# A change to a kernel

A Trainium2 kernel in Tile. Each change is traced through the code before it is run; then its result is given, and at the end why.

## The inputs

From the reference program:

~~~python
D_MODEL = 2048
BATCH = 1
SEQ = 256
DEPTH = 2
N_MIXERS = 3
ROPE_THETA = 500000.0
ROPE_FRACTION = 4
Q_BLOCK = 128
NORM_EPS = 1e-6
ADA_CHUNKS = 6
FFN_HIDDEN = -(-8 * D_MODEL // (3 * 256)) * 256
DA_HEADS = D_MODEL // 128
DA_QK_DIM = 64
DA_V_DIM = 2 * DA_QK_DIM
DA_Q_COLS = DA_HEADS * 2 * DA_QK_DIM
DA_IN = 2 * DA_Q_COLS + DA_HEADS * DA_V_DIM
SSD_INNER = 2 * D_MODEL
SSD_HEAD_DIM = 64
SSD_HEADS = SSD_INNER // SSD_HEAD_DIM
SSD_GROUPS = 8
SSD_HPG = SSD_HEADS // SSD_GROUPS
SSD_STATE = 128
SSD_CONV = 4
SSD_CHUNK = 128
SSD_CONV_DIM = SSD_INNER + 2 * SSD_GROUPS * SSD_STATE
SSD_IN = SSD_INNER + SSD_CONV_DIM + SSD_HEADS
SA_HEADS = D_MODEL // 128
SA_KV_HEADS = 4
SA_HEAD_DIM = 128
SA_REP = SA_HEADS // SA_KV_HEADS
IDX_HEADS = 16
IDX_DIM = 64
TOPK_MAX = 256
SA_IN = SA_HEADS * SA_HEAD_DIM + 2 * SA_KV_HEADS * SA_HEAD_DIM + IDX_HEADS * IDX_DIM + IDX_DIM + IDX_HEADS
kernel_name = 'hybrid_diffattn_ssd_dsa_block'
~~~

The reference program's inputs, by name, type and shape:

~~~text
x: float32 [1, 256, 2048]
c: float32 [1, 2048]
positions: int32 [1, 256]
norm1_g: float32 [2, 2048]
norm2_g: float32 [2, 2048]
ada_w: float32 [2, 2048, 12288]
ada_b: float32 [2, 12288]
ffn_w_gate_up: float32 [2, 2048, 11264]
ffn_w_down: float32 [2, 5632, 2048]
da_w_in: float32 [1, 2048, 6144]
da_w_out: float32 [1, 2048, 2048]
da_q_norm_g: float32 [1, 64]
da_k_norm_g: float32 [1, 64]
da_lambda_q1: float32 [1, 64]
da_lambda_k1: float32 [1, 64]
da_lambda_q2: float32 [1, 64]
da_lambda_k2: float32 [1, 64]
da_subln_g: float32 [1, 128]
ssd_w_in: float32 [1, 2048, 10304]
ssd_conv_w: float32 [1, 4, 6144]
ssd_conv_b: float32 [1, 6144]
ssd_dt_bias: float32 [1, 64]
ssd_a_log: float32 [1, 64]
ssd_d_skip: float32 [1, 64]
ssd_norm_g: float32 [1, 4096]
ssd_w_out: float32 [1, 4096, 2048]
sa_w_in: float32 [0, 2048, 4176]
sa_w_out: float32 [0, 2048, 2048]
sa_q_norm_g: float32 [0, 128]
sa_k_norm_g: float32 [0, 128]
sa_idx_k_norm_g: float32 [0, 64]
~~~

## The kernel

This version passes the check below. Parts that the changes do not touch are left out, as marked.

~~~python
import math
from collections import deque
from contextlib import ExitStack
import concourse.bass as bass
import concourse.tile as tile
from concourse import mybir
from concourse.bass_isa import ReduceOp
from concourse.masks import make_identity
from concourse._compat import with_exitstack
F32 = mybir.dt.float32
F32R = mybir.dt.float32r
BF16 = mybir.dt.bfloat16
I32 = mybir.dt.int32
AF = mybir.ActivationFunctionType
ALU = mybir.AluOpType
AX = mybir.AxisListType
PSUM = bass.MemoryType.PSUM
D = 2048
T = 256
F = 5632
EPS = 1e-6
NEG = -1.0e30
INV_FREQ = [1.0, 0.1939227432012558, 0.03760603070259094, 0.007292664609849453,
            0.0014142135623842478, 0.00027424818836152554, 5.3182957344688475e-05,
            1.0313385246263351e-05]
LAMBDA_INIT = 0.8 - 0.6 * math.exp(-0.3 * 0)
RAW_BUFS = 7
W_BUFS = 4
RIPE = 1
PACE = 2
N_EARLY = 6
EPI = 2
METER = 2000.0
def two_pi_parts():
    r = 2.0 * math.pi
    c1 = math.floor(r * 512.0) / 512.0
    r -= c1
    c2 = math.floor(r * 2.0 ** 21) / 2.0 ** 21
    r -= c2
    c3 = math.floor(r * 2.0 ** 33) / 2.0 ** 33
    return c1, c2, c3, r - c3
@with_exitstack
def block_kernel(ctx: ExitStack, tc: tile.TileContext, x, c, positions, norm1_g, norm2_g, ada_w, ada_b,
# ... lines 44 to 49 left out
        def __init__(self, engine, key, cost):
            self.engine, self.key, self.cost = engine, key, cost
        def __getattr__(self, name):
            fn = getattr(self.engine, name)
            def issue(dst, *a, **k):
                load[self.key] += self.cost(dst, a, k)
                return fn(dst, *a, **k)
            return issue
    def columns(ap):
        n = 1
        for d in ap.shape[1:]:
            n *= d
        return n
    pe = Metered(pe, "pe", lambda d, a, k: columns(d) * (0.42 if a and a[0].dtype == F32R else 0.84) + 3)
    dve = Metered(dve, "dve", lambda d, a, k: columns(d) * 1.04 + 65)
    const = ctx.enter_context(tc.tile_pool(name="const", bufs=1))
    rawp = ctx.enter_context(tc.tile_pool(name="rawp", bufs=RAW_BUFS))
    wp = ctx.enter_context(tc.tile_pool(name="wp", bufs=W_BUFS))
    actp = ctx.enter_context(tc.tile_pool(name="actp", bufs=8))
    rowp = ctx.enter_context(tc.tile_pool(name="rowp", bufs=1))
    t2 = ctx.enter_context(tc.tile_pool(name="t2", bufs=4))
    sm = ctx.enter_context(tc.tile_pool(name="sm", bufs=16))
    psum = ctx.enter_context(tc.tile_pool(name="psum", bufs=4, space=PSUM))
    ctx.enter_context(tc.manual_schedule())
    def bank(tag):
        return psum.tile([128, 512], F32, tag=tag, name=tag, bufs={"mm": 4, "wk": 3, "po": 1}[tag])
    def tmp(name="tmp"):
        return t2.tile([128, 512], F32, tag="t2", name=name)
    def small(n, name="sm"):
        return sm.tile([128, 8], F32, tag="sm", name=name)[:, :n]
    def bcast(ap1, n):
        return bass.AP(tensor=ap1.tensor, offset=ap1.offset, ap=[[0, 128], [1, n]])
# ... lines 82 to 87 left out
    ada = {"rate": 0.0, "acc": 0.0}
    free = {"wk": 3, "po": 1, "epi": EPI, "e0": 3, "e1": 1, "on": 1}
    def take(what, n=1):
        while free[what] < n:
            yield
        free[what] -= n
    def give(what, n=1):
        free[what] += n
# ... lines 96 to 98 left out
    def step_all():
        for g in list(active):
            if next(g, StopIteration) is StopIteration:
                active.remove(g)
        gap["n"] -= 1
        if pending and gap["n"] <= 0 and pending[0][0]():
            _, g, n = pending.popleft()
            gap["n"] = n
            if next(g, StopIteration) is not StopIteration:
                active.append(g)
    def room():
        if not ada.get("metered"):
            return True
        if max(load["dve"] + 1200.0 * len(ripe), load["dma"]) > load["pe"] + ada["metered"]:
            return False
        return True
    def tick():
        while ripe and ripe[0][0] <= 0:
            ripe.popleft()[1]()
        for r in ripe:
            r[0] -= 1
        ada["acc"] = min(ada["acc"] + ada["rate"], 4.0)
        for k in ("dve", "dma"):
            load[k] = max(load[k], load["pe"] - 4000.0)
        while ada["acc"] >= 1.0 and jobs and room():
            jobs.popleft()()
            ada["acc"] -= 1.0
# ... lines 126 to 128 left out
    def flush_jobs():
        while jobs or ripe:
            while ripe:
                ripe.popleft()[1]()
            if jobs:
                jobs.popleft()()
    def flush_steps():
        while active or pending:
            step_all()
    def step_until(gen):
        while gen in active:
            step_all()
    def pop():
        kind, fn = fifo.popleft()
        if kind == "c":
            fn()
            return
        if waiting["u"] <= 1:
            low_parts()
        done = fn()
        waiting[kind] -= 1 if done is None else done
        if kind == "u":
            tick()
    def flush():
        low_parts()
        while fifo:
            pop()
    def call(fn):
        fifo.append(("c", fn))
    def split_unit(w, row, col, n, p=wp):
        raw = rawp.tile([128, 2, 512], F32, tag="raw", name="raw")
        load["dma"] += 1460.0
        sp.dma_start(raw[:, :, :n], w[row:row + 256, col:col + n].rearrange("(a p) n -> p a n", p=128))
        wh = p.tile([128, 2, 512], F32R, tag="wh", name="wh", bufs=W_BUFS)
        wl = p.tile([128, 2, 512], F32R, tag="wl", name="wl", bufs=W_BUFS)
        act.copy(wh[:, :, :n], raw[:, :, :n])
        low_parts()
        lagging.append(lambda: dve.tensor_tensor(wl[:, :, :n], raw[:, :, :n], wh[:, :, :n].bitcast(F32),
                                                 op=ALU.subtract))
        return wh, wl
    def low_parts():
        while lagging:
            lagging.pop(0)()
    def push_unit(w, row, col, n, mm):
        while waiting["u"] >= limit["u"]:
            pop()
        u = split_unit(w, row, col, n)
        waiting["u"] += 1
        fifo.append(("u", lambda: mm(u)))
    def push_raw(w, row, col, fn):
        while waiting["a"] >= limit["a"]:
            pop()
        raw = rawp.tile([128, 2, 512], F32, tag="raw", name="raw")
        load["dma"] += 1460.0
        sp.dma_start(raw, w[row:row + 256, col:col + 512].rearrange("(a p) n -> p a n", p=128))
        waiting["a"] += 1
        fifo.append(("a", lambda: fn(raw)))
    def products(ps, hl, half, w, n, first, last):
        h, l = hl
        wh, wl = w
        for a in range(2):
            k = 2 * half + a
            pe.matmul(ps[:, :n], h[:, k, :], wh[:, a, :n], start=first and a == 0, stop=False)
            pe.matmul(ps[:, :n], h[:, k, :], wl[:, a, :n], start=False, stop=False)
            pe.matmul(ps[:, :n], l[:, k, :], wh[:, a, :n], start=False, stop=last and a == 1)
    class Banks:
        def __init__(self, tags=("mm", "mm")):
            self.tags = tags
            self.b = None
        def __call__(self):
            if self.b is None:
                self.b = [bank(t) for t in self.tags]
            return self.b
    tail = []
    def push_k4(bk, hq, w, row, col, n, first, last, keep=False):
        def run(u, half):
            def block(b):
                products(bk()[b], hq()[b], half, u, n, first and half == 0, last and half == 1)
            if keep:
                tail.append(block)
                return 0
            for b in range(2):
                block(b)
            return 1
        for half in range(2):
            push_unit(w, row + half * 256, col, n, lambda u, half=half: run(u, half))
    def split_act(src):
        h = actp.tile([128, 4, 128], F32R, tag="ah", name="ah")
        l = actp.tile([128, 4, 128], F32R, tag="al", name="al")
        act.copy(h, src)
        dve.tensor_tensor(l, src, h.bitcast(F32), op=ALU.subtract)
        return h, l
    ident = const.tile([128, 128], F32, name="ident")
    make_identity(nc, ident)
    class Columns:
        def __init__(self, groups):
            self.groups = groups
            self.st = rawp.tile([128, 8, 128], F32, tag="raw", name="stage")
            for i, (_, aps) in enumerate(groups):
                r = 0
                for a in aps:
                    pool.dma_start(self.st[r:r + a.shape[0], i, :], a)
                    r += a.shape[0]
        def finish(self, i):
            t = self.groups[i][0]
            n = t.shape[1]
            ps = bank("wk")
            pe.transpose(ps[:, :n], self.st[:n, i, :], ident[:n, :n])
            dve.tensor_copy(t, ps[:, :n])
    gcols = const.tile([128, 65], F32, name="gcols")
    bias_cols = [const.tile([128, 64], F32, name=f"bias{l}") for l in range(2)]
    bias_rows = ada_b.rearrange("l (v k p) -> l v k p", v=6, p=128)
    crows = rowp.tile([16, 128], F32, tag="acc", name="crows", bufs=2)
# ... lines 242 to 247 left out
    ps = bank("wk")
    pe.transpose(ps[:, :16], crows, ident[:16, :16])
    cT = const.tile([128, 16], F32, name="cT")
    act.activation(cT, ps[:, :16], AF.Silu)
    xt = [const.tile([128, D], F32, name=f"x_{b}") for b in range(2)]
    xq = [[xt[b][:, q * 512:(q + 1) * 512] for q in range(4)] for b in range(2)]
    ones = const.tile([128, 1], F32, name="ones")
    pool.memset(ones, 1.0)
    neghalf = const.tile([128, 16], F32, name="neghalf")
    pool.memset(neghalf, -0.5)
    c32 = const.tile([128, 1], F32, name="c32")
# ... lines 259 to 262 left out
    subc = const.tile([128, 1], F32, name="subc")
    def rstd_of(ss, n, count, name):
        v = small(n, name)
        pool.tensor_scalar(v, ss, 1.0 / count, EPS, op0=ALU.mult, op1=ALU.add)
        pool.tensor_tensor(v, v, neghalf[:, :n], op=ALU.pow)
        return v
    ssq = [[const.tile([128, 4], F32, name=f"ssq_{l}_{b}") for b in range(2)] for l in range(2)]
    def square_sum(src, dst):
        j = tmp("junk")
        act.activation(j, src, AF.Square, accum_out=dst)
    mods = {}
    def ada_job(layer, vec, finish, gate=False):
        st = {}
        last = 16 if gate else 15
        def unit(hf, k):
            def run():
                col = vec * D + hf * 1024
                raw = rawp.tile([128, 2, 512], F32, tag="raw", name="raw")
                rv = raw.rearrange("p a n -> p (a n)")
                load["dma"] += 1460.0
                if k == 16:
                    sp.dma_start(rv, bcast(ada_b[layer, col:col + 1024], 1024))
                else:
                    sp.dma_start(rv, ada_w[layer, k * 128:(k + 1) * 128, col:col + 1024])
                def use():
                    if k == 0:
                        st["acc"] = rowp.tile([128, 1024], F32, tag="acc", name="acc", bufs=2)
                        dve.tensor_scalar(st["acc"], rv, cT[:, 0:1], None, op0=ALU.mult)
                    else:
                        acc = st["acc"]
                        dve.scalar_tensor_tensor(acc, rv, 1.0 / 128.0 if k == 16 else cT[:, k:k + 1], acc,
                                                 op0=ALU.mult, op1=ALU.add)
                    if k == last:
                        acc = st["acc"]
                        ripe.append([1, lambda: finish(acc, hf)])
                ripe.append([RIPE, use])
            return run
        for hf in range(2):
            for k in range(last + 1):
                jobs.append(unit(hf, k))
    def to_cols(acc, finish):
        def steps():
            yield from take("wk")
            ps = bank("wk")
            for k in range(8):
                pe.matmul(ps[:, k:k + 1], acc[:, k * 128:(k + 1) * 128], ones, start=True, stop=True)
            yield
            finish(ps[:, :8])
            give("wk")
        active.append(steps())
    def fin_shift(key, bias):
        t = mods["T", key] = const.tile([128, 16], F32, name=f"sh{key}")
        def f(acc, hf):
            sl = slice(8 * hf, 8 * hf + 8)
            to_cols(acc, lambda ps: dve.tensor_tensor(t[:, sl], ps, bias[:, sl], op=ALU.add))
        return f
    def fin_scale(key, bias, g):
        t = mods["S", key] = const.tile([128, 16], F32, name=f"sc{key}")
        def f(acc, hf):
            sl = slice(8 * hf, 8 * hf + 8)
            def finish(ps):
                dve.tensor_tensor(t[:, sl], ps, bias[:, sl], op=ALU.add)
                dve.scalar_tensor_tensor(t[:, sl], t[:, sl], 1.0, g[:, sl], op0=ALU.add, op1=ALU.mult)
            to_cols(acc, finish)
        return f
    def fin_gate(key):
        def f(acc, hf):
            if hf == 0:
                mods["G", key] = rowp.tile([128, D], F32, tag="gate", name="gate")
            for i in range(2):
                o = hf * 1024 + i * 512
                pool.partition_all_reduce(mods["G", key][:, o:o + 512], acc[:, i * 512:(i + 1) * 512], 128,
                                          ReduceOp.add)
        return f
    class Norm:
        def __init__(self, par, S, Tm):
            self.par, self.S, self.Tm = par, S, Tm
            self.ps, self.r = {}, {}
            self.h = {q: [None, None] for q in range(4)}
        def rstd(self, b):
            s = small(1, "ssum")
            dve.tensor_reduce(s, ssq[self.par][b], axis=AX.X, op=ALU.add)
            self.r[b] = rstd_of(s, 1, D, "rstd")
        def start(self, b, q, tag="wk", on_dve=False):
            xn = tmp("xn")
            if on_dve:
                dve.tensor_scalar(xn, xq[b][q], self.r[b], None, op0=ALU.mult)
            else:
                act.mul(xn, xq[b][q], self.r[b])
            self.transposes(b, q, xn, tag)
        def transposes(self, b, q, xn, tag="wk"):
            ps = bank(tag)
            for i in range(4):
                pe.transpose(ps[:, i * 128:(i + 1) * 128], xn[:, i * 128:(i + 1) * 128], ident)
            self.ps[b, q] = ps
        def finish(self, b, q, on_act=False):
            ps = self.ps.pop((b, q))
            hm = tmp("hm")
            hm3 = hm.rearrange("p (k t) -> p k t", k=4)
            if on_act:
                h = actp.tile([128, 4, 128], F32R, tag="ah", name="ah")
                l = actp.tile([128, 4, 128], F32R, tag="al", name="al")
                for i in range(4):
                    k = 4 * q + i
                    act.activation(h[:, i, :], ps[:, i * 128:(i + 1) * 128], AF.Identity,
                                   bias=self.Tm[:, k:k + 1], scale=self.S[:, k:k + 1])
            for i in range(4):
                k = 4 * q + i
                dve.tensor_scalar(hm[:, i * 128:(i + 1) * 128], ps[:, i * 128:(i + 1) * 128],
                                  self.S[:, k:k + 1], self.Tm[:, k:k + 1], op0=ALU.mult, op1=ALU.add)
            if on_act:
                dve.tensor_tensor(l, hm3, h.bitcast(F32), op=ALU.subtract)
                self.h[q][b] = (h, l)
            else:
                self.h[q][b] = split_act(hm3)
        def push(self, w, col, n, bk, after=None):
            for q in range(4):
                push_k4(bk, lambda q=q: self.h[q], w, q * 512, col, n, q == 0, q == 3)
                if after and q == 1:
                    call(after)
    def cross(resid, norm, w, col, n, bk, xp, leave):
        xs = [split_unit(w, u * 256, col, n, xp) for u in range(4)]
        def first(b, q):
            for i in range(2):
                products(bk()[b], norm.h[q][b], i, xs[2 * q + i], n, q == 0 and i == 0, False)
        flush()
        for t in tail:
            t(0)
        resid(0)
        norm.rstd(0)
        for t in tail:
            t(1)
        waiting["u"] -= len(tail)
        tail.clear()
        norm.start(0, 0, on_dve=True)
        norm.start(0, 1)
        norm.finish(0, 0, True)
        first(0, 0)
        resid(1)
        norm.rstd(1)
        norm.finish(0, 1)
        norm.start(1, 0, on_dve=True)
        first(0, 1)
        norm.start(1, 1, "po")
        norm.finish(1, 0, True)
        norm.finish(1, 1)
        norm.start(0, 2)
        first(1, 0)
        first(1, 1)
        norm.start(1, 2)
        leave()
        for q in (2, 3):
            for b in range(2):
                norm.finish(b, q)
            if q == 2:
                norm.start(0, 3)
                norm.start(1, 3, "po")
            push_k4(bk, lambda q=q: norm.h[q], w, q * 512, col, n, False, q == 3)
    def residual(ps, b, ch, gate, par, final=False):
        t = tmp("res")
        dve.tensor_tensor(t, ps, gate[:, ch * 512:(ch + 1) * 512], op=ALU.mult)
        dve.tensor_tensor(xq[b][ch], xq[b][ch], t, op=ALU.add)
        if final:
            sp.dma_start(out[0, b * 128:(b + 1) * 128, ch * 512:(ch + 1) * 512], xq[b][ch])
        else:
            square_sum(xq[b][ch], ssq[par][b][:, ch:ch + 1])
    def residuals(bk, ch, key, par, final=False, blocks=(0, 1)):
        for b in blocks:
            residual(bk()[b], b, ch, mods["G", key], par, final)
    ph = ExitStack()
    dc = ph.enter_context(tc.tile_pool(name="dc", bufs=1))
    op_ = ph.enter_context(tc.tile_pool(name="op", bufs=8))
    pha = ExitStack()
    dp = pha.enter_context(tc.tile_pool(name="dp", bufs=1))
    cT32 = dp.tile([128, 512], F32, tag="on", name="cT32", bufs=1).rearrange("p (k m) -> p k m", m=32)
    dve.tensor_copy(cT32, cT[:, :, None].to_broadcast([128, 16, 32]))
    posi = dc.tile([128, 2], I32, name="posi")
    pool.dma_start(posi, positions.rearrange("o (b t) -> t (o b)", t=128))
    gbs, gcol = {}, {}
    for nm, g in (("q", q_g), ("k", k_g)):
        gbs[nm] = dc.tile([128, 16], F32, name=f"gb{nm}")
        pool.dma_start(gbs[nm], bcast(g[0], 16))
        gcol[nm] = dc.tile([128, 1], F32, name=f"gc{nm}")
        for cc in range(2):
            pool.dma_start(gcol[nm][64 * cc:64 * cc + 64, :], g[0].rearrange("(d o) -> d o", o=1))
    lv = cols0.st[:, 4:6, :].rearrange("p a (i d) -> p (a i) d", d=64)
    for i, v in enumerate((lq1, lk1, lq2, lk2)):
        pool.dma_start(lv[:, i, :], bcast(v[0], 64))
    ls = dc.tile([128, 2], F32, name="ls")
    def rotary_tables():
        posf = dc.tile([128, 2], F32, name="posf")
        dve.tensor_copy(posf, posi)
        ang = dc.tile([128, 2, 8], F32, name="ang")
        for i in range(8):
            dve.tensor_scalar(ang[:, :, i], posf, INV_FREQ[i], None, op0=ALU.mult)
        lm = tmp("lm")[:, :128].rearrange("p (i d) -> p i d", i=2)
        dve.tensor_tensor(lm, lv[:, 0:4:2, :], lv[:, 1:4:2, :], op=ALU.mult)
        dve.tensor_reduce(ls, lm, axis=AX.X, op=ALU.add)
# ... lines 461 to 463 left out
        for name, off in (("sin", 0.0), ("cos", 0.25)):
            t = dc.tile([128, 2, 8], F32, name=name)
            kk = dc.tile([128, 2, 8], F32, name=name + "k")
            kh = dc.tile([128, 2, 8], F32, name=name + "h")
# ... lines 468 to 471 left out
            dve.tensor_scalar(kh, kh, -1.5 * 2.0 ** 35, None, op0=ALU.add)
            dve.tensor_tensor(kk, kk, kh, op=ALU.subtract)
            yield
            src = ang
# ... lines 476 to 490 left out
        yield
        dve.tensor_tensor(nlam, ls[:, 1:2], ls[:, 0:1], op=ALU.subtract)
        dve.tensor_scalar(nlam, nlam, -LAMBDA_INIT, None, op0=ALU.add)
        for nm, sc in (("q", 0.125), ("k", 1.0)):
            gb, gc = gbs[nm], gcol[nm]
            A = dc.tile([128, 2, 16], F32, name=f"A{nm}")
            Bt = dc.tile([128, 2, 16], F32, name=f"B{nm}")
# ... lines 498 to 511 left out
    nlam = dc.tile([128, 1], F32, name="nlam")
    negm = dc.tile([128, 128], BF16, name="negm")
# ... lines 514 to 516 left out
    identb = dc.tile([128, 128], BF16, name="identb")
    dve.tensor_copy(identb, ident)
    S0 = const.tile([128, 16], F32, name="S0")
    T0 = const.tile([128, 16], F32, name="T0")
    norm_a = Norm(0, S0, T0)
    hT = norm_a.h
    def push_mods(q, item):
        sl = slice(4 * q, 4 * q + 4)
        for vec in range(2):
            st = {}
            def use(raw, u, st=st, vec=vec):
                if u == 0:
                    st["ps"] = bank(("po", "wk")[vec])
                for a in range(2):
                    k = 2 * u + a
                    g = k % 4
                    pe.matmul(st["ps"][32 * g:32 * g + 32, :], cT32[:, k, :], raw[:, a, :], start=(k < 4),
                              stop=(k >= 12), tile_position=(0, 32 * g), skip_group_check=True)
                if u == 7:
                    st["sb"] = tmp("adasb")
                    act.copy(st["sb"], st["ps"])
            def finish(st=st, vec=vec):
                ps2 = bank("wk")
                for i in range(4):
                    pe.matmul(ps2[:, i:i + 1], st["sb"][:, i * 128:(i + 1) * 128], c32, start=True, stop=True)
                t = S0 if vec else T0
                dve.tensor_tensor(t[:, sl], ps2[:, :4], b_cols[0, vec][:, sl], op=ALU.add)
                if vec:
                    dve.scalar_tensor_tensor(t[:, sl], t[:, sl], 1.0, n1c[0][:, sl], op0=ALU.add, op1=ALU.mult)
            for u in range(8):
                item(8 * vec + u)
                push_raw(ada_w[0], u * 256, vec * D + q * 512, lambda raw, u=u, use=use: use(raw, u))
                if u == 2 and vec == 1:
                    call(shift_finish)
                if u == 5 and vec == 1:
                    call(lambda: [norm_a.transposes(b, q, xns[b, q]) for b in range(2)])
            if vec == 0:
                shift_finish = finish
        return finish
    oT = [[] for _ in range(4)]
    wi = da_in[0]
# ... lines 558 to 561 left out
    def epilogue(nm, dst, n, src):
# ... lines 563 to 582 left out
        for b in range(2):
            rt = dp.tile([128, 8, 16], F32, tag="rt", name="rt", bufs=2)
# ... lines 585 to 595 left out
        for b in range(2):
# ... lines 597 to 601 left out
            act.activation(dst[:, :, b * 128:(b + 1) * 128], ps.rearrange("p (h t) -> p h t", h=4),
                           AF.Copy, scale=gcol[nm])
            give("wk")
        give("epi")
        ready[n] = dst
    def complete(n, src, in_psum):
        hg, i = keys[n]
        nm = ("q", "k", "v")[i]
        def ahead():
            return hg >= 2 and (begun, ended)[i == 2][hg - 2] < 3
        if in_psum:
            while ahead():
                step_all()
            if i < 2:
                tiles = []
                for b in range(2):
                    t = dp.tile([128, 512], F32, tag="qn", name="qn", bufs=2)
                    act.copy(t, src[b])
                    tiles.append(t)
                src = tiles
        def steps(src=src):
            while ahead():
                yield
            if i == 2:
                v = dp.tile([128, 2, 512], F32, tag="v", name="v", bufs=2)
                for b in range(2):
                    act.copy(v[:, b, :], src[b])
                ready[n] = v
            else:
                dst = dp.tile([128, 4, 256], F32, tag=f"{nm}T", name=f"{nm}T", bufs=2)
                yield from epilogue(nm, dst, n, src)
# ... lines 633 to 638 left out
    def attend(hg, qb, heads):
# ... lines 640 to 645 left out
        for i, h in enumerate(heads):
            for cc in range(2):
                r = slice(64 * cc, 64 * cc + 64)
                o = s3[cc][:, i, :]
                pe.matmul(o, qT[r, h, qb * 128:(qb + 1) * 128], kT[r, h, :nk], start=True, stop=False)
                pe.matmul(o[:, nk - 128:], identb, negm, start=False, stop=True)
        yield from take("e0")
        yield from take("e1")
# ... lines 654 to 658 left out
        for cc in range(2):
            m, n = mx[:, 4 * cc:4 * cc + nh], sums[:, 4 * cc:4 * cc + nh]
            dve.tensor_reduce(m, s3[cc], axis=AX.X, op=ALU.max, negate=True)
            ex = dp.tile([128, 512], F32, tag=f"e{cc}", name=f"e{cc}", bufs=(3, 1)[cc])
            ex = ex.rearrange("p (h k) -> p h k", h=nh)
            for i in range(nh):
                act.activation(ex[:, i, :], s3[cc][:, i, :], AF.Exp, bias=m[:, i:i + 1], accum_out=n[:, i:i + 1])
            e.append(ex)
        give("wk", 2)
# ... lines 668 to 680 left out
        ps = bank("wk")
# ... lines 682 to 686 left out
        a = e[0]
        act.copy(a, p3)
        give("wk")
        yield
# ... lines 691 to 693 left out
        if heads[0] == 0:
            yield from take("po")
            pos[hg, qb] = bank("po")
        while (hg, qb) not in pos:
            yield
        po = pos[hg, qb]
        for i, h in enumerate(heads):
            for kb in range(qb + 1):
                pe.matmul(po[:, h * 128:(h + 1) * 128], a[:, i, kb * 128:(kb + 1) * 128],
                          v[:, kb, h * 128:(h + 1) * 128], start=(kb == 0), stop=(kb == qb))
        give("e0")
# ... lines 705 to 711 left out
        for h in range(4):
            hs = slice(h * 128, (h + 1) * 128)
            act.activation(sq[:, hs], po[:, hs], AF.Square, accum_out=ss[:, h:h + 1])
        on = dp.tile([128, 512], F32, tag="on", name="on", bufs=1)
        act.copy(on, po)
        give("po")
        yield
        pool.tensor_tensor(ss, ss, r0, op=ALU.mult)
# ... lines 720 to 728 left out
        ps = bank("wk")
# ... lines 730 to 734 left out
        oh = op_.tile([128, 4, 128], F32R, tag="oh", name="oh")
        ol = op_.tile([128, 4, 128], F32R, tag="ol", name="ol")
        act.activation(oh, ps3, AF.Copy, scale=subc)
        dve.scalar_tensor_tensor(ol, ps3, subc, oh.bitcast(F32), op0=ALU.mult, op1=ALU.subtract)
        give("wk")
        oT[hg].append((oh, ol))
    for hg in range(4):
        for qb, heads in ((0, (0, 1, 2, 3)), (1, (0, 1)), (1, (2, 3))):
            pending.append((lambda hg=hg: index[hg, 0] in ready and index[hg, 1] in ready,
                            attend(hg, qb, heads), PACE))
    def push_early(n, q, half):
# ... lines 746 to 749 left out
        def run(u):
            for b in range(2):
                products(bk()[b], hT[q][b], half, u, 512, half == 0, half == 1)
        push_unit(wi, q * 512 + half * 256, i * D + hg * 512, 512, run)
        if half == 1:
            def collect():
                if q == 0:
                    tg = ("oh", "ol")[n % 2]
                    part[n] = [op_.tile([128, 4, 128], F32, tag=tg, name=f"part{tg}")
                               .rearrange("p a n -> p (a n)") for b in range(2)]
                for b in range(2):
                    if q == 0:
                        act.copy(part[n][b], bk()[b])
                    else:
                        dve.tensor_tensor(part[n][b], part[n][b], bk()[b], op=ALU.add)
                if q == 3:
                    complete(n, part[n], False)
            call(collect)
    ada_job(0, 3, fin_shift("f0", b_cols[0, 3]))
    ada_job(0, 4, fin_scale("f0", b_cols[0, 4], n2c[0]))
    ada_job(0, 2, fin_gate("m0"), gate=True)
    xns = {}
    e0s = [dp.tile([128, 512], F32, tag="e0", name="e0", bufs=3) for b in range(2)]
    e1s = [dp.tile([128, 512], F32, tag=t, name=t, bufs=n) for t, n in (("e0", 3), ("e1", 1))]
    vs = dp.tile([128, 2, 512], F32, tag="v", name="v", bufs=2)
    vs = [vs[:, b, :] for b in range(2)]
    def first_item(i):
# ... lines 777 to 779 left out
        elif i == 7:
            def small_columns():
                for k in range(3):
                    cols0.finish(k)
                dve.tensor_scalar(subc, gcols[:, 64:65], 1.0 - LAMBDA_INIT, None, op0=ALU.mult)
            call(small_columns)
        elif i in (6, 9):
            b = i // 9
            def squares():
                for q in range(4):
                    square_sum(xq[b][q], ssq[0][b][:, q:q + 1])
                norm_a.rstd(b)
            call(squares)
        elif i == 11:
            def normed():
                for q in range(4):
                    for b in range(2):
                        t = xns[b, q] = (tmp("xn") if q == 0 else (e0s, e1s, vs)[q - 1][b])
                        act.mul(t, xq[b][q], norm_a.r[b])
            call(normed)
    LAG = 7
# ... lines 801 to 803 left out
    def item(i, q):
        if q == 0:
            first_item(i)
            return
        if i == (1 if q == 1 else 2):
            call(scale_finish[q - 1])
        if i == (2 if q == 1 else 4):
            call(lambda: [norm_a.finish(b, q - 1) for b in range(2)])
        p = 16 * (q - 1) + i
        if p == 3:
            flush()
        if p == 4 or i == LAG and q > 1:
            todo.extend((n, q - 1, half) for n in range(n_early) for half in range(2))
            span[:] = p, 16 * q + LAG - 1
        while todo and len(todo) * (span[1] - span[0]) > 2 * n_early * (span[1] - p):
            push_early(*todo.popleft())
    for q in range(4):
        if q == 1:
            call(lambda: active.append(rotary_tables()))
            call(lambda: ada.update(rate=2.0, metered=METER))
        scale_finish[q] = push_mods(q, lambda i, q=q: item(i, q))
    call(scale_finish[3])
    call(lambda: [norm_a.finish(b, 3) for b in range(2)])
    while todo:
        push_early(*todo.popleft())
    call(lambda: ada.update(rate=2.0))
    for n in range(n_early):
        for half in range(2):
            push_early(n, 3, half)
    for n in range(n_early, 12):
        hg, i = keys[n]
        bk = Banks()
        norm_a.push(wi, i * D + hg * 512, 512, bk)
        call(lambda n=n, bk=bk: complete(n, bk(), True))
    wo = da_out[0]
    bks = [Banks(t) for t in (("mm", "mm"), ("mm", "mm"), ("wk", "wk"), ("wk", "po"))]
    for ch in (0, 1):
        for g in range(3):
            push_k4(bks[ch], lambda g=g: oT[g], wo, g * 512, ch * 512, 512, g == 0, False)
    call(flush_steps)
    for ch in (0, 1):
        push_k4(bks[ch], lambda: oT[3], wo, 3 * 512, ch * 512, 512, False, True)
    for ch in (2, 3):
        for g in range(4):
            push_k4(bks[ch], lambda g=g: oT[g], wo, g * 512, ch * 512, 512, g == 0, g == 3, ch == 3 and g >= 2)
            if (ch, g) == (2, 2):
                call(flush_jobs)
            if g == 3 and ch == 2 or ch == 3 and g < 2:
                call(lambda i=(0, 1, 2)[(g + 1) % 4]: residuals(bks[i], i, "m0", 1))
    pha.close()
    phx = ExitStack()
    xp = phx.enter_context(tc.tile_pool(name="xp0", bufs=1))
    def leave_da():
        phx.close()
        ph.close()
    def dump(end):
        flush()
        for b in range(2):
            for t in tail:
                t(b)
            end["resid"](b)
        end["leave"]()
        for b in range(2):
            sp.dma_start(out[0, b * 128:(b + 1) * 128, :], xt[b])
    end = {"resid": lambda b: residuals(bks[3], 3, "m0", 1, blocks=(b,)), "xp": xp, "leave": leave_da}
    if upto == "da":
        dump(end)
        return
    def ffn(layer, end, first_jobs, final):
        key = f"f{layer}"
        st = {}
        top, low = ExitStack(), ExitStack()
        wgu, wdn = ffn_gu[layer], ffn_dn[layer]
        norm = Norm(1, mods["S", key], mods["T", key])
        def enter():
            end["leave"]()
            if layer == 0:
                ssd_consts()
            st["low"] = low.enter_context(tc.tile_pool(name=f"low{layer}", bufs=1))
            st["top"] = top.enter_context(tc.tile_pool(name=f"top{layer}", bufs=1))
            first_jobs()
            ada.update(rate=len(jobs) / 164, metered=0)
        aT = []
        def gate_done(bk, sg):
            for b in range(2):
                s = tmp("sg")
                act.activation(s, bk()[b], AF.Silu)
                sg.append(s)
        def up_done(j, bk, sg):
            for b in range(2):
                dve.tensor_tensor(sg[b], sg[b], bk()[b], op=ALU.mult)
            def rest():
                yield
                at = []
                for b in range(2):
                    ps = bank("wk")
                    for i in range(4):
                        pe.transpose(ps[:, i * 128:(i + 1) * 128], sg[b][:, i * 128:(i + 1) * 128], ident)
                    t = st["top" if j < 6 else "low"].tile([128, 4, 128], F32, name=f"aT_{j}_{b}")
                    act.copy(t, ps.rearrange("p (k t) -> p k t", k=4))
                    at.append(t)
                aT.append(at)
            active.append(rest())
        hl = {}
        def split(j):
            hl[j] = [split_act(aT[j][b]) for b in range(2)]
        for j in range(11):
            sg = []
            bk = Banks()
            if j == 0:
                cross(end["resid"], norm, wgu, 0, 512, bk, end["xp"], enter)
            else:
                norm.push(wgu, j * 512, 512, bk)
            call(lambda bk=bk, sg=sg: gate_done(bk, sg))
            bk = Banks()
            norm.push(wgu, F + j * 512, 512, bk, (lambda: split(0)) if j == 10 else None)
            call(lambda j=j, bk=bk, sg=sg: up_done(j, bk, sg))
            if layer == 0 and j in (2, 4):
                call(ssd_load if j == 2 else ssd_finish)
        nxt = {}
        def down():
            flush_jobs()
            ada_job(layer, 5, fin_gate(key), gate=True)
            ada["rate"] = 34 / 72
        def free_top():
            top.close()
            if not final:
                phx = ExitStack()
                nxt["xp"] = phx.enter_context(tc.tile_pool(name=f"xp{layer + 1}", bufs=1))
                nxt["leave"] = lambda: (phx.close(), low.close())
        call(down)
        bks = [Banks(t) for t in (("mm", "mm"), ("mm", "mm"), ("wk", "wk"), ("wk", "po"))]
        order = [(j, ch) for j in range(9) for ch in range(4)]
        order += [(j, ch) for j in (9, 10) for ch in range(3)] + [(9, 3), (10, 3)]
        for j, ch in order:
            if (j, ch) == (0, 2):
                call(flush_steps)
            push_k4(bks[ch], lambda j=j: hl[j], wdn, j * 512, ch * 512, 512, j == 0, j == 10, j >= 9 and ch == 3)
            if ch == 0 and j < 10:
                call(lambda j=j: split(j + 1))
            if (j, ch) == (6, 0):
                call(free_top)
            if j == 10 and ch < 3:
                if ch == 0:
                    call(flush_jobs)
                call(lambda ch=ch: residuals(bks[ch], ch, key, 0, final))
        nxt["resid"] = lambda b: residuals(bks[3], 3, key, 0, final, blocks=(b,))
        if final:
            flush()
# ... lines 953 to 958 left out
    H = {}
    def ssd_consts():
        const2 = ctx.enter_context(tc.tile_pool(name="const2", bufs=1))
        for nm, n in (("cw0", 96), ("cw1", 96), ("cb", 80), ("dsk", 64), ("aneg", 64), ("dtb", 64)):
            H[nm] = const2.tile([128, n], F32, name=nm)
    def ssd_load():
        cwv = conv_w[0].rearrange("w (k p) -> (w k) p", p=128)
        H["cols"] = Columns([(H["cw0"], [cwv[0:96]]), (H["cw1"], [cwv[96:192]]),
                             (H["cb"], [conv_b[0].rearrange("(k p) -> k p", p=128),
                                        ssd_ng[0].rearrange("(k p) -> k p", p=128)])])
        for nm, v in (("dsk", d_skip), ("aneg", a_log), ("dtb", dt_bias)):
            act.dma_start(H[nm], bcast(v[0], 64))
    def ssd_finish():
        for i in range(3):
            H["cols"].finish(i)
        act.activation(H["aneg"], H["aneg"], AF.Exp)
        dve.tensor_scalar(H["aneg"], H["aneg"], -1.0, None, op0=ALU.mult)
    def jobs0():
        ada_job(1, 0, fin_shift("m1", b_cols[1, 0]))
        ada_job(1, 1, fin_scale("m1", b_cols[1, 1], n1c[1]))
        ada_job(1, 3, fin_shift("f1", b_cols[1, 3]))
    end = ffn(0, end, jobs0, False)
    if upto == "ffn0":
        dump(end)
        return
    ph, phd, phb = ExitStack(), ExitStack(), ExitStack()
    S = {}
    norm = Norm(0, mods["S", "m1"], mods["T", "m1"])
    acd = tc.dram_tile([64, 256], F32, name="acd")
    ada_f1 = fin_scale("f1", b_cols[1, 4], n2c[1])
    def enter():
        end["leave"]()
        sc_ = ph.enter_context(tc.tile_pool(name="sc", bufs=1))
        for g in range(8):
            S["yT", g] = sc_.tile([128, 2, 4, 128], F32, name=f"yT{g}")
        sd = phd.enter_context(tc.tile_pool(name="sd", bufs=1))
        S["cb"] = sd.tile([128, 8, 384], F32, name="cb")
        for nm in ("dt", "acum"):
            S[nm] = sd.tile([128, 2, 64], F32, name=nm)
        for nm in ("toend", "eac1"):
            S[nm] = sd.tile([128, 64], F32, name=nm)
        bp = S["bp"] = phb.enter_context(tc.tile_pool(name="bp", bufs=1))
        S["all1"] = bp.tile([128, 128], F32, name="all1")
        pool.memset(S["all1"], 1.0)
        tri = S["tri"] = bp.tile([128, 128], F32, name="tri")
# ... lines 1004 to 1006 left out
        S["bc"] = bp.tile([128, 16, 256], F32, name="bc")
        ada_job(1, 4, ada_f1)
        ada_job(1, 2, fin_gate("m1"), gate=True)
        ada["rate"] = len(jobs) / 180
    def tap(j, ct):
        t = H[f"cw{j // 2}"]
        i = (j % 2) * 48 + ct
        return t[:, i:i + 1]
    def conv(ps, dst, ct):
        act.activation(dst, ps, AF.Identity, bias=H["cb"][:, ct:ct + 1], scale=tap(3, ct))
        for j in range(3):
            s = 3 - j
            dve.scalar_tensor_tensor(dst[:, s:], ps[:, :256 - s], tap(j, ct), dst[:, s:],
                                     op0=ALU.mult, op1=ALU.add)
    def conv_tiles(banks, n, dst, cts):
        for b in range(2):
            act.copy(dst[:, :, b * 128:(b + 1) * 128], banks[b][:, :n * 128].rearrange("p (k c) -> p k c", k=n))
        yield
        for p in range(0, n, 2):
# ... lines 1026 to 1036 left out
    def start(gen):
        if next(gen, StopIteration) is not StopIteration:
            active.append(gen)
        return gen
    def step_sizes(ps):
        bp, dt, acum = S["bp"], S["dt"], S["acum"]
        xr, e, z, z2, s = [bp.tile([128, 2, 64], F32, name=f"dt_{i}") for i in range(5)]
# ... lines 1044 to 1063 left out
        ps = bank("wk")
        for b in range(2):
            pe.matmul(ps[:, b * 64:(b + 1) * 64], S["tri"], z[:, b, :], start=True, stop=True)
        pe.matmul(ps[:, 128:192], S["all1"], z[:, 0, :], start=True, stop=True)
        dve.tensor_copy(acum, ps[:, 0:128].rearrange("p (b h) -> p b h", b=2))
        dve.tensor_tensor(S["toend"], ps[:, 128:192], acum[:, 0, :], op=ALU.subtract)
        yield
        act.activation(S["toend"], S["toend"], AF.Exp)
        act.activation(S["eac1"], acum[:, 1, :], AF.Exp)
        ps = bank("wk")
        for b in range(2):
            pe.transpose(ps[0:64, b * 128:(b + 1) * 128], acum[:, b, :], ident)
        at = bp.tile([64, 256], F32, name="at")
# ... lines 1077 to 1079 left out
    def state_products():
        bc, cb, tri = S["bc"], S["cb"], S["tri"]
        for g in range(8):
            ps = bank("wk")
            pe.matmul(ps[:, 0:256], bc[:, g, 0:128], bc[:, 8 + g, :], start=True, stop=True)
            pe.matmul(ps[:, 256:384], bc[:, g, 128:256], bc[:, 8 + g, 128:256], start=True, stop=True)
            dve.tensor_tensor(cb[:, g, 0:128], ps[:, 0:128], tri, op=ALU.mult)
            act.copy(cb[:, g, 128:256], ps[:, 128:256])
            dve.tensor_tensor(cb[:, g, 256:384], ps[:, 256:384], tri, op=ALU.mult)
            if g % 2:
                yield
    def hb(ap):
        return ap[:, :, None].to_broadcast([128, 8, 64])
    def h3(ap):
        return ap.rearrange("p (h d) -> p h d", d=64)
    def x_steps(g, banks):
        gp, h0 = S["gp"], 8 * g
        xc = gp.tile([128, 4, 256], F32, tag="xc", name="xc")
        yield from conv_tiles(banks, 4, xc, 4 * g)
        while g and yg[g - 1] in active:
            yield
        xdt = S["xdt", g] = gp.tile([128, 2, 512], F32, tag="xdt", name="xdt")
        xsd = S["xsd", g] = gp.tile([128, 2, 512], F32, tag="xsd", name="xsd")
# ... lines 1103 to 1109 left out
    def load_decay(g):
        abc = S["abc", g] = S["gp"].tile([128, 8, 256], F32, tag="abc", name="abc")
        sp.dma_start(abc, bass.AP(tensor=acd.tensor, offset=acd.offset + 8 * g * 256,
                                  ap=[[0, 128], [256, 8], [1, 256]]))
    def y_steps(g, sz):
# ... lines 1115 to 1117 left out
        for b in range(2):
            for h in range(8):
                act.activation(dec[b][:, h, :], dec[b][:, h, :], AF.Relu, bias=acum[:, b, h0 + h:h0 + h + 1],
                               scale=-1.0)
            yield
        act.activation(dec[0], dec[0], AF.Exp, scale=-1.0)
        yield
        xdt, xsd = S["xdt", g], S["xsd", g]
        act.activation(dec[1], dec[1], AF.Exp, scale=-1.0)
        def masked(b):
            cbd = cb[:, g, 0:128] if b == 0 else cb[:, g, 256:384]
            dve.tensor_tensor(dec[b], dec[b], cbd[:, None, :].to_broadcast([128, 8, 128]), op=ALU.mult)
        def intra(b):
            py = bank("wk")
            for h in range(8):
                pe.matmul(py[:, h * 64:(h + 1) * 64], dec[b][:, h, :], xdt[:, b, h * 64:(h + 1) * 64],
                          start=True, stop=True)
            return py
        masked(0)
# ... lines 1137 to 1140 left out
        py = intra(0)
# ... lines 1142 to 1144 left out
        pi = bank("wk")
        pe.matmul(pi, cb[:, g, 128:256], xe, start=True, stop=True)
        dve.tensor_tensor(y[0], py, y[0], op=ALU.add)
        dve.tensor_tensor(y[0], y[0], sz[:, 0, :], op=ALU.mult)
        S["free", g] = True
        yield
        ss = [small(1, "yss") for _ in range(2)]
# ... lines 1152 to 1189 left out
                def then():
                    yield from last
                    yield from state_products()
# ... lines 1193 to 1196 left out
    for g in range(8):
        bk = Banks()
        norm.push(wi, 4096 + g * 512, 512, bk)
        def take_x(g=g, bk=bk):
            if g == 0:
                flush_steps()
                phb.close()
                S["gp"] = phb.enter_context(tc.tile_pool(name="gp", bufs=1))
            else:
                step_until(xg[g - 1])
                while ("free", g - 1) not in S:
                    step_all()
            load_decay(g)
            xg[g] = start(x_steps(g, bk()))
# ... lines 1211 to 1213 left out
        def take_z(g=g, bk=bk):
            step_until(xg[g])
            if g:
                step_until(yg[g - 1])
            sz = S["gp"].tile([128, 2, 512], F32, tag="sz", name="sz")
            for b in range(2):
                act.activation(sz[:, b, :], bk()[b], AF.Silu)
            yg[g] = start(y_steps(g, sz))
# ... lines 1222 to 1224 left out
    def split(cp, g):
        if g == 7 and cp == 0:
            flush_steps()
        hl[cp, g] = [split_act(S["yT", g][:, b]) for b in range(2)]
    nxt = {}
    def free_work():
        phb.close()
        phd.close()
        phx = ExitStack()
        nxt["xp"] = phx.enter_context(tc.tile_pool(name="xp_s", bufs=1))
        nxt["leave"] = lambda: (phx.close(), ph.close())
    order = [(g, ch) for g in range(8) for ch in (0, 1)] + [(g, ch) for g in range(6) for ch in (2, 3)]
    order += [(6, 2), (7, 2), (6, 3), (7, 3)]
    bks = [Banks(t) for t in (("mm", "mm"), ("mm", "mm"), ("wk", "wk"), ("wk", "po"))]
    seen = []
    for g, ch in order:
# ... lines 1241 to 1246 left out
    for g, ch in order:
# ... lines 1248 to 1253 left out
        push_k4(bks[ch], lambda cp=cp, g=g: hl[cp, g], wo, g * 512, ch * 512, 512, g == 0, g == 7, g >= 6 and ch == 3)
# ... lines 1255 to 1264 left out
_INS = ['x', 'c', 'positions', 'norm1_g', 'norm2_g', 'ada_w', 'ada_b', 'ffn_w_gate_up', 'ffn_w_down',
# ... lines 1266 to 1268 left out
def kernel(**inputs):
# ... lines 1270 to 1274 left out
    for name in _INS:
        a = _np.ascontiguousarray(inputs[name])
        arrays[f"in_{name}"] = a
        args.append(nc.dram_tensor(f"in_{name}", a.shape, mybir.dt.from_np(a.dtype), kind="ExternalInput").ap())
    o = nc.dram_tensor("out_0", (1, T, D), F32, kind="ExternalOutput").ap()
# ... lines 1280 to 1284 left out
~~~

## The check

Each version is built for the chip and then run in the instruction-level simulator with its race detector on. The run must end, and the outputs must be finite and agree with the reference within bounds. A version can fail by a data race, a semaphore race, a deadlock, NaN or inf, wrong values, a read of memory that it has not written, or a refusal by the build. The simulator fills memory that was never written with NaN and refuses most reads of bytes that still belong to an earlier tile. Tile gives a tile its slot at its first write; tiles of one tag take their slots in the order in which the code first writes them, while other ready work may be reordered; a deadlock over slots is found when the kernel is built.

## Change 1, to the kernel above

~~~diff
--- before.py
+++ after.py
@@ -343,13 +343,13 @@
             s = small(1, "ssum")
             dve.tensor_reduce(s, ssq[self.par][b], axis=AX.X, op=ALU.add)
             self.r[b] = rstd_of(s, 1, D, "rstd")
-        def start(self, b, q, tag="wk", on_dve=False):
+        def scaled(self, b, q, on_dve=False):
             xn = tmp("xn")
             if on_dve:
                 dve.tensor_scalar(xn, xq[b][q], self.r[b], None, op0=ALU.mult)
             else:
                 act.mul(xn, xq[b][q], self.r[b])
-            self.transposes(b, q, xn, tag)
+            return xn
         def transposes(self, b, q, xn, tag="wk"):
             ps = bank(tag)
             for i in range(4):
@@ -358,23 +358,25 @@
         def finish(self, b, q, on_act=False):
             ps = self.ps.pop((b, q))
             hm = tmp("hm")
+            h = actp.tile([128, 4, 128], F32R, tag="ah", name="ah")
+            l = actp.tile([128, 4, 128], F32R, tag="al", name="al")
             hm3 = hm.rearrange("p (k t) -> p k t", k=4)
-            if on_act:
-                h = actp.tile([128, 4, 128], F32R, tag="ah", name="ah")
-                l = actp.tile([128, 4, 128], F32R, tag="al", name="al")
-                for i in range(4):
+            for a in range(2):
+                for i in (2 * a, 2 * a + 1):
                     k = 4 * q + i
-                    act.activation(h[:, i, :], ps[:, i * 128:(i + 1) * 128], AF.Identity,
-                                   bias=self.Tm[:, k:k + 1], scale=self.S[:, k:k + 1])
-            for i in range(4):
-                k = 4 * q + i
-                dve.tensor_scalar(hm[:, i * 128:(i + 1) * 128], ps[:, i * 128:(i + 1) * 128],
-                                  self.S[:, k:k + 1], self.Tm[:, k:k + 1], op0=ALU.mult, op1=ALU.add)
-            if on_act:
-                dve.tensor_tensor(l, hm3, h.bitcast(F32), op=ALU.subtract)
-                self.h[q][b] = (h, l)
-            else:
-                self.h[q][b] = split_act(hm3)
+                    o, p = hm3[:, i, :], ps[:, i * 128:(i + 1) * 128]
+                    if on_act:
+                        act.activation(o, p, AF.Identity, bias=self.Tm[:, k:k + 1], scale=self.S[:, k:k + 1])
+                    else:
+                        dve.tensor_scalar(o, p, self.S[:, k:k + 1], self.Tm[:, k:k + 1],
+                                          op0=ALU.mult, op1=ALU.add)
+            for a in range(2):
+                k2 = slice(2 * a, 2 * a + 2)
+                act.copy(h[:, k2, :], hm3[:, k2, :])
+            for a in range(2):
+                k2 = slice(2 * a, 2 * a + 2)
+                dve.tensor_tensor(l[:, k2, :], hm3[:, k2, :], h[:, k2, :].bitcast(F32), op=ALU.subtract)
+            self.h[q][b] = (h, l)
         def push(self, w, col, n, bk, after=None):
             for q in range(4):
                 push_k4(bk, lambda q=q: self.h[q], w, q * 512, col, n, q == 0, q == 3)
@@ -394,30 +396,35 @@
             t(1)
         waiting["u"] -= len(tail)
         tail.clear()
-        norm.start(0, 0, on_dve=True)
-        norm.start(0, 1)
-        norm.finish(0, 0, True)
-        first(0, 0)
+        norm.transposes(0, 0, norm.scaled(0, 0, True))
+        norm.transposes(0, 1, norm.scaled(0, 1))
+        norm.finish(0, 0)
+        xn02 = norm.scaled(0, 2)
         resid(1)
         norm.rstd(1)
-        norm.finish(0, 1)
-        norm.start(1, 0, on_dve=True)
+        first(0, 0)
+        norm.finish(0, 1, True)
+        norm.transposes(1, 0, norm.scaled(1, 0, True))
         first(0, 1)
-        norm.start(1, 1, "po")
-        norm.finish(1, 0, True)
-        norm.finish(1, 1)
-        norm.start(0, 2)
+        norm.transposes(1, 1, norm.scaled(1, 1), "po")
+        norm.finish(1, 0)
+        norm.transposes(0, 2, xn02)
+        xn12 = norm.scaled(1, 2)
+        norm.finish(1, 1, True)
         first(1, 0)
+        norm.finish(0, 2)
+        norm.transposes(1, 2, xn12)
         first(1, 1)
-        norm.start(1, 2)
         leave()
+        norm.transposes(0, 3, norm.scaled(0, 3))
+        norm.transposes(1, 3, norm.scaled(1, 3), "po")
+        norm.finish(1, 2, True)
         for q in (2, 3):
-            for b in range(2):
-                norm.finish(b, q)
-            if q == 2:
-                norm.start(0, 3)
-                norm.start(1, 3, "po")
+            if q == 3:
+                norm.finish(0, 3)
+                norm.finish(1, 3, True)
             push_k4(bk, lambda q=q: norm.h[q], w, q * 512, col, n, False, q == 3)
+            low_parts()
     def residual(ps, b, ch, gate, par, final=False):
         t = tmp("res")
         dve.tensor_tensor(t, ps, gate[:, ch * 512:(ch + 1) * 512], op=ALU.mult)
@@ -846,10 +853,10 @@
     for ch in (2, 3):
         for g in range(4):
             push_k4(bks[ch], lambda g=g: oT[g], wo, g * 512, ch * 512, 512, g == 0, g == 3, ch == 3 and g >= 2)
-            if (ch, g) == (2, 2):
+            if (ch, g) == (2, 1):
                 call(flush_jobs)
-            if g == 3 and ch == 2 or ch == 3 and g < 2:
-                call(lambda i=(0, 1, 2)[(g + 1) % 4]: residuals(bks[i], i, "m0", 1))
+            if (ch, g) in ((2, 2), (2, 3), (3, 0)):
+                call(lambda i=(0, 1, 2)[g - 2]: residuals(bks[i], i, "m0", 1))
     pha.close()
     phx = ExitStack()
     xp = phx.enter_context(tc.tile_pool(name="xp0", bufs=1))
~~~

### Trace

**Step 1. The diff in order.**
- `Norm.start` becomes `scaled`. It returns the `xn` tile (tag `t2`, 4 slots), and the transposes are now called separately.
- `finish` always writes `hm` on one engine (ACT or DVE), then `h` by two ACT copies and `l` by two DVE subtracts. Tags: `t2`, `ah`, `al` (8 slots each).
- `cross` is reordered. `xn02` and `xn12` are made early, and `resid(1)` and `norm.rstd(1)` come before `first(0, 0)`. Banks `wk` (3), `po` (1), `mm` (4).
- `low_parts()` is added after each late `push_k4` of `cross`.
- In the attention output projection, `flush_jobs` moves from (2, 2) to (2, 1). The residual calls move to (2, 2), (2, 3), (3, 0), and their index becomes `(0, 1, 2)[g - 2]`.

**Step 2. Is every operand of the new `finish` legal and written first?**
`o` is `hm3[:, i, :]`, [128, 128] fp32 in SBUF; `p` is 128 columns of a PSUM bank. ACT and DVE may both read PSUM, as the Trainium skill's PSUM page states. For a=0, i runs 0, 1; for a=1, i runs 2, 3, so all 512 columns of `hm` are written. The copies take k 0:2 and 2:4, covering `h`, and the subtracts cover `l` likewise. The values `hm - h` match the earlier split. `self.h[q][b] = (h, l)` closes this.

**Step 3. Do the PSUM banks in `cross` run out?**
The last residual channel holds one `wk` (block 0) and `po` (block 1). `resid(0)` reads the first before the transposes begin.
- (0,0) and (0,1) take `wk`; `finish(0, 0)` and `finish(0, 1)` come before (1,0) takes one.
- (1,1) takes `po` after `resid(1)` has read it.
- (0,2) follows `finish(1, 0)`; (1,2) follows `finish(0, 2)`.
- (0,3) takes `wk` with only (1,2) outstanding; (1,3) takes `po` after `finish(1, 1)`.

At most two transpose banks of `wk` are held at once. The order written supplies each bank's last reader before its reuse.

**Step 4. Can `xn02` block the four `t2` slots?**
First writes go xn00, xn01, hm00, xn02, res, junk, hm01, xn10, xn11, hm10, xn12, hm11. `xn02` stays live until `norm.transposes(0, 2, xn02)`, after `finish(1, 0)`. By xn10 the users of xn00, xn01, hm00, res, junk and hm01 all precede it in the code, so only `xn02` must be held.
A strict rotation would give xn10 the slot of `xn02` (four positions before), whose reader comes later on PE, and that would be a cycle. Slots are taken from a free pool rather than in rotation, and three others can be free. At hm10 the tiles `xn02`, hm10 and possibly xn11 are held, still within four. This closes on the free pool.

**Step 5. Are `h`, `l` and `wl` present when products read them?**
`first(0, 0)` follows `finish(0, 0)`, `first(0, 1)` follows `finish(0, 1)`, and the block 1 pair follows `finish(1, 0)` and `finish(1, 1)`. For q=2, `finish(0, 2)` and `finish(1, 2)` precede `push_k4`; for q=3 both finishes sit under `if q == 3` before it. Eight pairs fit the eight slots of `actp`.
The four `xs` low parts are issued by `flush()`, whose first line is `low_parts()`. The added `low_parts()` only issues a subtract earlier, on a unit whose `wh` has already been issued. Nothing is lost.

**Step 6. Is the gate ready at the earlier residual?**
`flush_jobs` is called after the (2, 1) units and the first residual after the (2, 2) units. The fifo keeps that order, and the flush runs every job and ripe entry, including the one that fills `mods["G", "m0"]`. Channels 0 and 1 had their last `push_k4` with `oT[3]` and `True` before the ch (2, 3) loop, so their sums are complete. The move closes.

**Step 7. Which channel does each residual call take?**
The expression is `(0, 1, 2)[g - 2]`, evaluated when the lambda is made.
- (2, 2): g=2, index 0, value 0.
- (2, 3): g=3, index 1, value 1.
- (3, 0): g=0, index -2. In a tuple of three, -2 names the second element, so the value is 1, not 2.

The old expression gave (g+1)%4 = 0, 1, 2 for g = 3, 0, 1, hence channels 0, 1, 2. The new one gives 0, 1, 1. Channel 2 is never handed to `residuals`, and channel 1 is added twice. Channel 3 is still done by `resid`, with `residuals(bks[3], 3, "m0", 1, blocks=(b,))`.

**Step 8. Does the second read of `bks[1]` fault by itself?**
The tiles are two `mm` banks. The next `mm` tiles are allocated in `cross` by `bk()` after this call, so the banks still hold channel 1. The second call adds the gated sum to `xq[b][1]` again: finite, but wrong.

**Step 9. What does the missing channel leave unwritten?**
`residual` with `final=False` runs `square_sum(xq[b][ch], ssq[par][b][:, ch:ch + 1])`. With par=1 it writes columns 0, 1, 1 and, from `resid`, 3. `ssq` is allocated from `const` with no memset. Layer 0's opening norm uses `ssq[0]`, not `ssq[1]`, so no earlier printed line writes `ssq[1][b][:, 2]`.
Then `norm.rstd(0)` in the first `cross`, with `Norm(1, ...)`, runs `dve.tensor_reduce(s, ssq[self.par][b], axis=AX.X, op=ALU.add)` over all four columns. Column 2 was never written in this kernel. The `const` pool is opened first and stays open throughout, so those bytes belong to no earlier tile; they hold the NaN fill.

**Step 10. Where does it go?**
The sum `s` is NaN, `rstd_of` gives NaN, and `scaled(0, 0, True)` multiplies `xq[0][0]` by it. Every column of the norm, the FFN products and finally `out` receives NaN. The `bks[2]` banks are written and never read, which blocks no slot.

**Step 11. Forecast.**
The reordered `cross` closes in every place traced; only step 4 leans on slot choice. The index in step 7 is certain on every schedule. It gives two faults: channel 1 doubled with channel 2 absent (finite), and NaN through column 2 of `ssq[1]`. NaN is met at the first reduction of the FFN norm, long before any comparison of values. The cause is an unwritten column, so a label of unwritten read is the near alternative, but such memory is filled with NaN and not refused. The expected failure is NaN.

Verdict before the run: it produces NaN or inf (chance of passing: 3 in 100).

### Result

The version read memory that it had not written, or went out of bounds.

~~~text
RuntimeError: Attempt to read data for sbuf tensor ssq_1_0_114 (id: 21) accessed memory that's partially uninitialized
~~~

## Trying a fix

Steps 7 and 9 found this. `ssq_1_0_114` is `ssq[1][0]`, and "partially uninitialized" is its column 2; the simulator refuses that read rather than returning NaN. The repair must yield 0, 1, 2 for g = 2, 3, 0; `% 4` does, and `residuals` gets channel 2.

~~~diff
--- before.py
+++ after.py
@@ -857,5 +857,5 @@
                 call(flush_jobs)
             if (ch, g) in ((2, 2), (2, 3), (3, 0)):
-                call(lambda i=(0, 1, 2)[g - 2]: residuals(bks[i], i, "m0", 1))
+                call(lambda i=(0, 1, 2)[(g - 2) % 4]: residuals(bks[i], i, "m0", 1))
     pha.close()
     phx = ExitStack()
~~~

The three calls now take channels 0, 1 and 2, each after its own last product, so all four columns of `ssq[1]` are written and channel 1 is added once. Channel 2 also releases its two `wk` banks before `cross` needs them. What remains is the reordered `cross`: `xn02` held among four `t2` slots, and the earlier `low_parts()`. Slots from a free pool make a deadlock there unlikely. Chance of passing: 87 in 100.

The patched version passed the check.

The run confirms that column 2 of `ssq[1]` now has its writer and that the outputs agree with the reference; the patched version was not run on a chip. The patch cures the fault, adds no order and gives up no part of the change. The lambda's default could equally hold `4 * (ch - 2) + g - 2` or any other mapping of the three calls, in order, to 0, 1, 2. The reordered `cross` passed only together with the rest, so no hunk of it is proven alone.

## Why change 1 failed

The deciding rule is ordinary Python indexing: a negative index counts from the end, so -2 in a tuple of three is its middle element and raises no error. Before the change, the index `(g + 1) % 4` was never negative at the three calls, and each channel had its own call.

By the code a chip would be harmed too (not run). It would sum whatever the column held, and channels 1 and 2 of `xt` would be wrong even if that column happened to be harmless.

The trace in hindsight. The cause was reached in steps 7 and 9.

Steps 10 and 11 misjudged how it shows; the NaN fill in step 9 agrees with the check. Step 11, "such memory is filled with NaN and not refused", is false in its second half: the message refuses the read itself. The NaN spread in step 10 was not seen, since the run stopped at that read.

Step 5, "The four `xs` low parts are issued by `flush()`", is false: `split_unit` calls `low_parts()` before its own append, so three are issued by later `split_unit` calls and one by `flush()`.

Step 4 rested on a free-pool assumption. The patched version, which keeps the reordered `cross`, settles for the check that its slots and banks suffice.

To carry over. When a change rewrites an index expression over a wrapped set of loop values, evaluate it for each value, negative results included, and check that every column a later reduction reads still gets its writer.
